# A change to a kernel

A Trainium2 kernel in raw Bass. Each change is traced through the code before it is run; then its result is given, and at the end why.

## The inputs

From the reference program:

~~~python
D_MODEL = 1024
BATCH = 1
SEQ = 256
DEPTH = 1
CHUNK = 64
HGRN_HEADS = 4
HGRN_DK = 128
HGRN_DV = 128
HGRN_WIDTH = HGRN_HEADS * HGRN_DK
HGRN_VWIDTH = HGRN_HEADS * HGRN_DV
HGRN_BLOCK = 16
HGRN_F_MIN = 1e-30
MLA_HEADS = 4
MLA_Q_RANK = 256
MLA_KV_RANK = 128
MLA_NOPE = 128
MLA_ROPE = 64
MLA_V = 128
MLA_QK = MLA_NOPE + MLA_ROPE
ROPE_THETA = 10000.0
Q_BLOCK = 128
MASK_VALUE = -1e30
S5_GROUPS = 32
S5_GROUP_CH = 16
S5_STATE = 64
S5_WIDTH = S5_GROUPS * S5_GROUP_CH
S5_DT_MIN = 0.001
S5_DT_MAX = 0.1
LRU_WIDTH = 512
LRU_BLOCKS = 8
LRU_BLOCK_W = LRU_WIDTH // LRU_BLOCKS
LRU_CONV = 4
LRU_C = 8.0
N_BRANCH = 4
BRANCH_WIDTH = 512
N_EXPERTS = 32
TOP_K = 4
EXPERT_FF = 1024
SWIGLU_ALPHA = 1.702
SWIGLU_LIMIT = 7.0
EXPERT_BLOCK = 256
DEEPNORM_ALPHA = (2.0 * DEPTH) ** 0.25
DEEPNORM_BETA = (8.0 * DEPTH) ** -0.25
LN_EPS = 1e-5
RMS_EPS = 1e-6
D_IN = sum(IN_SPLITS)
IN_OFFSETS = tuple(int(v) for v in np.cumsum(IN_SPLITS)[:-1])
~~~

The reference program's inputs, by name, type and shape:

~~~text
x: float32 [1, 256, 1024]
positions: int32 [1, 256]
w_in: float32 [1, 1024, 8128]
b_gate: float32 [1, 4, 1024]
hgrn_lb_logits: float32 [1, 512]
hgrn_norm_w: float32 [1, 512]
mla_q_norm_w: float32 [1, 256]
mla_wq_b: float32 [1, 256, 768]
mla_kv_norm_w: float32 [1, 128]
mla_wkv_b: float32 [1, 128, 1024]
s5_a_re: float32 [1, 32, 64]
s5_a_im: float32 [1, 32, 64]
s5_log_dt: float32 [1, 32]
s5_b_re: float32 [1, 32, 64, 16]
s5_b_im: float32 [1, 32, 64, 16]
s5_c_re: float32 [1, 32, 16, 64]
s5_c_im: float32 [1, 32, 16, 64]
s5_d: float32 [1, 32, 16]
s5_w_glu: float32 [1, 512, 512]
s5_b_glu: float32 [1, 512]
lru_conv_w: float32 [1, 4, 512]
lru_conv_b: float32 [1, 512]
lru_wa: float32 [1, 8, 64, 64]
lru_ba: float32 [1, 512]
lru_wx: float32 [1, 8, 64, 64]
lru_bx: float32 [1, 512]
lru_a_param: float32 [1, 512]
w_branch: float32 [1, 4, 512, 1024]
w_out: float32 [1, 1024, 1024]
ln1_w: float32 [1, 1024]
ln1_b: float32 [1, 1024]
ln2_w: float32 [1, 1024]
ln2_b: float32 [1, 1024]
router_w: float32 [1, 1024, 32]
router_b: float32 [1, 32]
moe_w1: float32 [1, 32, 1024, 2048]
moe_b1: float32 [1, 32, 2048]
moe_w2: float32 [1, 32, 1024, 1024]
moe_b2: float32 [1, 32, 1024]
~~~

## The kernel

This version passes the check below. Parts that the changes do not touch are left out, as marked.

~~~python
from contextlib import ExitStack
import numpy as np
import concourse.bass as bass
from concourse import mybir
ALU = mybir.AluOpType
ACT = mybir.ActivationFunctionType
F32 = mybir.dt.float32
I32 = mybir.dt.int32
U8 = mybir.dt.uint8
U32 = mybir.dt.uint32
X = mybir.AxisListType.X
P = 128
SEQ = 256
D = 1024
KD = D // P
TH = SEQ // P
HEADS = 4
# ... lines 18 to 27 left out
NE = 32
TOPK = 4
FF = 1024
CAP = 64
# ... lines 32 to 35 left out
LIMIT, SWA = 7.0, 1.702
# ... lines 37 to 46 left out
SLOT = 2048
R1 = 8
NU = 6
NW1 = 4
UNIT = 2 * SLOT
DOUBLE = 2 * UNIT
NDBL = 5
ROUND = 5
# ... lines 55 to 72 left out
STREAM = weight_stream()
PROJ = [c for c in STREAM if c[0] in COL]
NPAIR = NE // 2
# ... lines 76 to 79 left out
COMB_BANK = (6, 7, 2, 3)
LOGIT_BANK = (4, 4)
RANK_BANK = (6, 5)
def encoder_layer(nc, A, out, dbg=None):
    with ExitStack() as ctx:
        def sb(name, shape, dt=F32):
            return ctx.enter_context(nc.sbuf_tensor(name, shape, dt))
        def sem(name):
            return ctx.enter_context(nc.semaphore(name))
        banks = ctx.enter_context(nc.psum_tensor("banks", [P, 8, 512], F32))
        bank = [banks[:, i, :] for i in range(8)]
# ... lines 91 to 94 left out
        ident = sb("ident", [P, P])
# ... lines 96 to 98 left out
        earlier = sb("earlier", [P, P])
# ... lines 100 to 104 left out
        iota = sb("iota", [P, SEQ])
# ... lines 106 to 200 left out
        g1, g2, g3 = m(512), m(512), m(512)
        ln_w, ln_b = at(m.o, D), at(m.o + D, D)
        actT = m(4, P)
        y_pair = m(D)
        wselT = m(2, P)
        wsel = m(2, P)
        sel = m(2, 2 * CAP)
        esel = m(CAP)
        logits = m(2, NE)
        wfull, rank = m(2, NE + 1), m(2, NE + 1)
        member = m(2, NE)
        top = m(2, 8)
        b2_all = m(D)
        cmp = at(cmp_at, NITEM, 96)
        wTd = m(2, P)
        rb = m(NE)
        rw = m(KD, NE)
        item_off = m(NITEM)
        item_ef = m(NITEM)
        cand = m(3, 96)
        counts = logits[:, 0, :]
# ... lines 222 to 230 stand in the diff
            s_psum smax_ready sexp_ready p_norm pT_psum pT_ready o_psum o_evac lbe_req lbe_ready lv_ready lv_psum lv_used mask_in hs_clear cross_ready
            ho_psum ho_sq hss_psum yA_ready merge_psum merge_used acc_ready xres_in ln_in sum_ready x_hat_ready cols_in rw_summed rw_const_psum rw_const_ready member_ready counts_ready nmr_ready
            hT_psum hT_act rw_in logit_psum rs_req rs_ready rb_in b_in topexp_req topexp_ready route_ready rank_psum wT_psum wT_ready esel_ready sel_ready sel_first mix_psum xg_first xg_psum xg_part expert_chunk_used gmin_ready sig_ready act_ready at_psum at_ready ypair_vec ypair_act
            wsel_ready wselT_psum wselT_ready comb_psum comb_used ln2_in out_ready out_sent v_chain f_chain a_chain g_chain items_ready spilled reloaded
            """.split()
        S = {n: sem(n) for n in names}
        def v_(name, i=0, n=1):
            return vec[:, VR[name] + i:VR[name] + i + n]
        turn = R1 // 2 - (len(STREAM) - 4)
        slot_of = {c: (i + turn) % R1 for i, c in enumerate(STREAM)}
        assert [slot_of[("wo", i)] for i in range(4)] == [4, 5, 6, 7]
        pieces = 2
        first_in = [sem(f"first_in{i}") for i in range(pieces)]
# ... lines 244 to 276 left out
        def double_source(e, d):
            if d < 2:
                return w1[e, 512 * d:512 * d + 512, :].rearrange("(p k) n -> p (k n)", k=4)
            return w2[e]
        def unit_source(e, c):
            return double_source(e, c // 2)[:, UNIT * (c % 2):UNIT * (c % 2) + UNIT]
        def place(d):
            return (d + NDBL - 1) % NDBL * DOUBLE
        def unit_at(m):
# ... lines 286 to 291 stand in the diff
            def load(e, c):
                sp.dma_start(unit_at(e * NU + c), unit_source(e, c)).then_inc(unit_landed[c], 16)
            def load_half(m):
                sp.dma_start(unit_at(m), unit_source(m // NU, m % NU)).then_inc(double_landed[m // 2 - NU // 2], 16)
            x_rows = A["xT"].rearrange("p (k t) -> p k t", k=KD)
            shape, src = chunk_source(STREAM[0])
            first = slot(slot_of[STREAM[0]], *shape)
            for i in range(pieces):
                ks = slice(KD // pieces * i, KD // pieces * (i + 1))
                sp.dma_start(xT[:, ks, :], x_rows[:, ks, :]).then_inc(first_in[i], 16)
                sp.dma_start(first[:, ks, :], src[:, ks, :]).then_inc(first_in[i], 16)
            for i, c in enumerate(STREAM):
                if i == 0:
                    continue
                if c == ("wo", 0):
                    sp.wait_ge(S["cross_ready"], 1)
                    load(0, 0)
                if i >= R1:
                    sp.wait_ge(S["chunk_used"], i - R1 + 1)
                shape, src = chunk_source(c)
                sp.dma_start(slot(slot_of[c], *shape), src).then_inc(landed[i % R1], 16)
            sp.wait_ge(S["yA_ready"], 2)
            load(0, 1)
            sp.wait_ge(S["chunk_used"], used_up("wb", 1, 1))
            load(0, 2)
            sp.wait_ge(S["chunk_used"], used_up("wb", 0, 1))
            load(0, 3)
            sp.wait_ge(S["acc_ready"], 4)
# ... lines 320 to 322 left out
            sp.wait_ge(S["chunk_used"], used_up("wo", 1))
            load_half(7)
            sp.wait_ge(S["chunk_used"], used_up("wo", 3))
            load_half(8)
            load_half(9)
            for m in range(2 * NDBL, 3 * NU):
                sp.wait_ge(S["expert_chunk_used"], m - 2 * NDBL + 1)
                load_half(m)
            def load_double(p, k):
                sp.wait_ge(S["expert_chunk_used"], p * (2 * NU) + (3 * NU + 2 * k - 2 * NDBL + 2))
                sp.dma_start(store[:, bass.ds(place(p * NU + (3 * NU // 2 + k)), DOUBLE)], double_source(p * 2 + (3 + k // 3), k % 3)).then_inc(double_landed[k], 16)
            with sp.Fori(0, NPAIR - 3) as p:
                for k in range(NU):
# ... lines 336 to 347 stand in the diff
            sp.wait_ge(S["items_ready"], 1)
            n_items = sp.value_load(item_e[0:1, NITEM:NITEM + 1], min_val=0, max_val=NITEM)
            with sp.If(n_items > 0):
                with sp.Fori(0, n_items) as j:
                    e = sp.value_load(item_e[0:1, bass.ds(j, 1)], min_val=0, max_val=NE - 1)
                    for c in range(NU):
                        sp.wait_ge(S["expert_chunk_used"], j * NU + NE * NU)
                        sp.dma_start(unit_at(LAST + c), unit_source(e, c)).then_inc(unit_landed[c], 16)
            sp.wait_ge(S["out_ready"], 1)
            sp.dma_start(out[0][0:P, :], y_acc[:, 0, :]).then_inc(S["out_sent"], 16)
            for dh in range(2):
                sp.wait_ge(S["out_ready"], 2 + dh)
                sp.dma_start(out[0][P:2 * P, 512 * dh:512 * dh + 512], y_acc[:, 1, 512 * dh:512 * dh + 512]).then_inc(S["out_sent"], 16)
            sp.wait_ge(S["out_sent"], 48)
        @block.gpsimd
        def _(pool):
# ... lines 364 to 370 left out
            link(nc.gpsimd.affine_select(out=ident[:, :], in_=ident[:, :], compare_op=ALU.not_equal, fill=1.0,
                                         base=0, pattern=[[-1, P]], channel_multiplier=1))
# ... lines 373 to 375 left out
            nc.gpsimd.iota(iota_i[:, :], pattern=[[1, SEQ]], base=0, channel_multiplier=0).then_inc(S["iota_ready"], 1)
            link(nc.gpsimd.memset(blockmask[:, :], 1.0))
            link(nc.gpsimd.affine_select(out=blockmask[:, :], in_=blockmask[:, :], compare_op=ALU.is_ge, fill=0.0,
                                         base=0, pattern=[[-16, 8]], channel_multiplier=1))
            link(nc.gpsimd.affine_select(out=blockmask[:, :], in_=blockmask[:, :], compare_op=ALU.is_ge, fill=0.0,
                                         base=15, pattern=[[16, 8]], channel_multiplier=-1))
            link(nc.gpsimd.memset(headmask[:, :], 1.0))
            link(nc.gpsimd.affine_select(out=headmask[:, :], in_=headmask[:, :], compare_op=ALU.is_ge, fill=0.0,
                                         base=0, pattern=[[-32, HEADS]], channel_multiplier=1))
            link(nc.gpsimd.affine_select(out=headmask[:, :], in_=headmask[:, :], compare_op=ALU.is_ge, fill=0.0,
                                         base=31, pattern=[[32, HEADS]], channel_multiplier=-1))
            link(nc.gpsimd.memset(earlier[:, :], 1.0))
            nc.gpsimd.affine_select(out=earlier[:, :], in_=earlier[:, :], compare_op=ALU.is_gt, fill=0.0,
                                    base=0, pattern=[[1, P]], channel_multiplier=-1).then_inc(S["const_ready"], 1)
# ... lines 390 to 394 left out
        def _(act):
# ... lines 396 to 403 left out
            for tile_, src in ((wa, "lru_wa"), (wx, "lru_wx")):
                act.dma_start(tile_[:, :, :].rearrange("p a b -> p (a b)"), A[src]).then_inc(S["lru_in"], 16)
# ... lines 406 to 409 left out
            def projected(c):
# ... lines 411 to 413 left out
                act.wait_ge(S["chunk_used"], STREAM.index(c) + 1)
                return bank[i % 2]
            def evac_gate(n):
                b = projected(("gl", n))
                for j in range(2):
                    ins = nc.scalar.activation(merge_gate[:, 2 * n + j, :], b[:, j * SEQ:(j + 1) * SEQ], ACT.Sigmoid,
                                               bias=v_("bgate", 2 * n + j))
# ... lines 421 to 429 left out
            nc.scalar.activation(small[:, 364:368], small[:, 360:364], ACT.Exp, scale=-1.0).then_inc(S["expa_ready"], 1)
# ... lines 431 to 438 left out
            for i in range(2):
                b = projected(("su", i))
                nc.scalar.activation(su[:, 2 * i:2 * i + 2, :].rearrange("p a b -> p (a b)"), b[:, :], ACT.Copy).then_inc(S["proj_evac"], 1)
            for i in range(4):
                act.wait_ge(S["gate_psum"], i + 1)
                nc.scalar.activation(lr_r[:, i, :], bank[3 + i][:, 0:SEQ], ACT.Sigmoid, bias=v_("ba", i)).then_inc(S["gate_act"], 1)
                nc.scalar.activation(lr_i[:, i, :], bank[3 + i][:, SEQ:], ACT.Sigmoid, bias=v_("bx", i)).then_inc(S["gate_act"], 1)
            act.wait_ge(S["sp_ready"], 1)
            act.wait_ge(S["gate_act"], 8)
            for i in range(4):
                nc.scalar.activation(lr_t[:, i, :], lr_r[:, i, :], ACT.Tanh, scale=small[:, 380 + i:381 + i]).then_inc(S["lru_exp"], 1)
                nc.scalar.activation(lx[:, i, 0:SEQ], lr_r[:, i, :], ACT.Exp, scale=small[:, 384 + i:385 + i]).then_inc(S["lru_exp"], 1)
            act.wait_ge(S["lru_exp"], 8)
            for i in range(4):
                nc.scalar.activation(lr_r[:, i, :], lr_r[:, i, :], ACT.Exp, scale=small[:, 376 + i:377 + i]).then_inc(S["lru_exp"], 1)
# ... lines 454 to 457 left out
            nc.scalar.activation(cq_s.rearrange("p a b -> p (a b)"), b[:, :], ACT.Copy).then_inc(S["proj_evac"], 1)
            for i in range(4):
                act.wait_ge(S["prep_psum"], i + 1)
                dst = (bT[:, 0], bT[:, 1], cT[:, 0], cT[:, 1])[i]
                nc.scalar.activation(dst.rearrange("p a b -> p (a b)"), bank[3 + i][:, :], ACT.Copy, scale=-1.0 if i == 3 else 1.0)\
                    .then_inc(S["prep_evac"], 1)
            def trig(q):
                act.wait_ge(S["f_ready"], q + 1)
                s, c = sinT[q % 2].rearrange("p a b -> p (a b)"), cosT[q % 2].rearrange("p a b -> p (a b)")
                nc.scalar.activation(s, s, ACT.Sin, scale=TWO_PI_LOW).then_inc(S["trig_ready"], 1)
                nc.scalar.activation(c, c, ACT.Sin, scale=-TWO_PI_LOW, bias=half_pi[:, 0:1]).then_inc(S["trig_ready"], 1)
# ... lines 469 to 480 left out
            def evac_decay(i):
                b = projected(("hf", i))
                nc.scalar.activation(hg_f[:, 512 * i:512 * i + 512], b[:, :], ACT.Sigmoid)
                nc.scalar.activation(hg_k[:, 512 * i:512 * i + 512], b[:, :], ACT.Sigmoid, scale=-1.0).then_inc(S["proj_evac"], 1)
# ... lines 485 to 489 left out
            nc.scalar.activation(ckv, b[:, 0:SEQ], ACT.Copy).then_inc(S["proj_evac"], 1)
            evac_decay(0)
            root(rst.rearrange("p a b -> p (a b)"), 1)
            for i in range(4):
                if i == 0:
                    act.wait_ge(S["glu_psum"], 1)
                if i == 2:
                    act.wait_ge(S["chunk_used"], STREAM.index(("wglu", 0)) + 1)
# ... lines 498 to 502 left out
            for n in range(6):
                if n < 5:
                    act.wait_ge(S["mla_psum"], n + 1)
                else:
                    act.wait_ge(S["chunk_used"], STREAM.index(("wkv", 0)) + 1)
                dst = (qn[:, 0:2], qn[:, 2:4], kn[:, 0:2], kn[:, 2:4], vv[:, 0], vv[:, 1])[n]
                if n < 4:
                    dst = dst.rearrange("p a b -> p (a b)")
                nc.scalar.activation(dst, bank[(6, 7, 5, 6, 7, 5)[n]][:, :], ACT.Copy).then_inc(S["mla_evac"], 1)
# ... lines 512 to 516 left out
            for n in range(8 + 2):
# ... lines 518 to 524 left out
                if n >= 1 and n - 1 < 8:
# ... lines 526 to 528 left out
                    nc.scalar.activation(probsT[i % 2][:, 0:nk, :].rearrange("p a b -> p (a b)"), bank[5][:, 0:nk * P], ACT.Copy).then_inc(S["pT_ready"], 1)
                if n >= 2 and n % 2 == 1:
                    h = (n - 3) // 2
                    act.wait_ge(S["o_psum"], h + 1)
                    nc.scalar.activation(yT[:, 1, h, :], bank[7][:, 0:SEQ], ACT.Copy).then_inc(S["o_evac"], 1)
# ... lines 534 to 558 left out
            act.dma_start(b2_all[0:NE, :], A["moe_b2"]).then_inc(S["b_in"], 16)
            def x_hat(half):
                for k in range(4):
                    ins = nc.scalar.activation(rows_apart(h_tok[:, half, :], k), every_second(x_res[:, half, :], k), ACT.Identity,
                                               scale=norm1[:, half, 14:15], bias=norm1[:, half, 15:16])
                ins.then_inc(S["x_hat_ready"], 1)
            def turned(r):
# ... lines 566 to 579 left out
            def gathered(g, first=False):
                act.wait_ge(S["xg_first"], g + 1)
                for k in range(KD):
                    if k == 4:
                        act.wait_ge(S["xg_psum"], g + 1)
                    src = first_place(k) if first else bank[2 + k // 4][:, (k % 4) * P:(k % 4 + 1) * P]
                    ins = nc.scalar.activation(xg[:, k, :], src, ACT.Identity,
                                               scale=ln1_cols[:, 2 * KD + k:2 * KD + k + 1], bias=ln1_cols[:, 3 * KD + k:3 * KD + k + 1])
                    if k % 2:
                        ins.then_inc(S["xg_part"], 1)
            def weights(m_):
                act.wait_ge(S["wselT_psum"], m_ + 1)
                nc.scalar.activation(wselT.rearrange("p a b -> p (a b)"), bank[7][:, 0:256], ACT.Copy).then_inc(S["wselT_ready"], 1)
            def expert(n, u, weights_of=None, gather_next=None):
                act.wait_ge(S["gmin_ready"], n + 1)
                nc.scalar.activation(g3, g1, ACT.Sigmoid, scale=SWA).then_inc(S["sig_ready"], 1)
                if weights_of is not None:
                    weights(weights_of)
                act.wait_ge(S["at_psum"], n + 1)
                nc.scalar.activation(actT.rearrange("p a b -> p (a b)"), bank[5][:, :], ACT.Copy).then_inc(S["at_ready"], 1)
                if gather_next is not None:
                    gathered(gather_next)
                act.wait_ge(S["expert_chunk_used"], n * NU + NU)
                nc.scalar.activation(y_pair[64 * u:64 * u + 64, 0:512], bank[4][0:64, :], ACT.Copy).then_inc(S["ypair_act"], 1)
            gathered(0, first=True)
            act.wait_ge(S["topexp_req"], 1)
            for half in range(2):
                nc.scalar.activation(wfull[:, half, 0:NE], logits[:, half, :], ACT.Exp, bias=small[:, 232 + half:233 + half]).then_inc(S["topexp_ready"], 1)
            act.wait_ge(S["wT_psum"], 1)
# ... lines 609 to 619 stand in the diff
                with act.Fori(0, n_items) as j:
                    gathered(j + NPAIR)
                    expert(j + NE, 0, j + NPAIR)
            for half in range(2):
                root(small[:, 314:315], 6 + half)
        @block.tensor
        def _(pe):
            mm = nc.tensor.matmul
            st = [0]
            pj = [0]
            def chunk(c):
                i = st[0]
                assert STREAM[i] == c, (STREAM[i], c)
                st[0] += 1
                pe.wait_ge(landed[i % R1], need[c])
# ... lines 635 to 705 left out
            for i in range(4):
                for q in range(4):
                    src = b_exp[:, i, 4 * q:4 * q + 4, :].rearrange("p a b -> p (a b)") if i < 2 else c_exp[:, i - 2, q, :]
# ... lines 709 to 754 left out
            pe.wait_ge(S["proj_evac"], PROJ.index(("ckv", 0)) + 1)
# ... lines 756 to 831 left out
            for n in range(1, 8):
                level(n - 1)
                scores(n)
                c, part = filler[n]
# ... lines 836 to 899 left out
            def bias(n):
                pe.wait_ge(S["esel_ready"], n + 1)
                for i in range(2):
                    for ct in range(2):
                        r = NE * (2 * i + ct)
                        mm(bank[i][64 * ct:64 * ct + 64, :], esel[r:r + NE, :], b1_all[r:r + NE, :], start=True, stop=False, tile_position=(r, 64 * ct))
# ... lines 906 to 942 left out
            last.then_inc(S["xg_psum"], 1)
            def gather(g, ks, cols=2 * CAP):
                if ks[0] == 0:
                    pe.wait_ge(S["sel_ready"], g + 1)
                for k in ks:
                    for half in range(2):
                        last = mm(bank[2 + k // 4][:, (k % 4) * P:(k % 4) * P + cols], h_tok[:, half, k * P:k * P + P], sel[:, half, 0:cols],
                                  start=half == 0, stop=half == 1)
                    if k == 3:
                        last.then_inc(S["xg_first"], 1)
                    elif k == KD - 1:
                        last.then_inc(S["xg_psum"], 1)
            def add_sum(i):
                half, dh = i // 2, i % 2
                return mm(bank[COMB_BANK[i]][:, :], ident[:, :], y_acc[:, half, 512 * dh:512 * dh + 512], start=True, stop=False)
            def first_unit(c):
                pe.wait_ge(unit_landed[c], 16)
# ... lines 960 to 972 stand in the diff
                def unit(c):
                    k = 3 * u + c // 2
                    if c % 2 == 0:
                        pe.wait_ge(double_landed[k], p * 16 + 32)
                    return unit_at(2 * (r * NU + NU // 2 + k) + c % 2)
                return unit
            def first_layer(unit, u, g, last_expert=False, first=False, gather_of=None, combine_of=None):
                col = u * CAP
                for c in range(NW1):
                    pe.wait_ge(S["xg_part"], g * NW1 + c + 1)
# ... lines 983 to 989 stand in the diff
                        gather(gather_of, (2 * c - 4, 2 * c - 3))
                    if combine_of is not None and c >= 2:
                        combine(combine_of, combine_of * 2 + 2, P, (c - 2,))
                    w = unit(c).rearrange("p (k n) -> p k n", k=2)
                    if c < NW1 - 1:
                        for kk in range(2):
                            for i in range(2):
                                for ct in range(2):
                                    last = mm(bank[i][64 * ct:64 * ct + 64, :], xg[:, 2 * c + kk, col:col + CAP],
                                              w[:, kk, i * FF + ct * 512:i * FF + ct * 512 + 512], start=False, stop=False)
                    else:
                        for i in range(2):
                            for kk in range(2):
                                for ct in range(2):
                                    last = mm(bank[i][64 * ct:64 * ct + 64, :], xg[:, 2 * c + kk, col:col + CAP],
                                              w[:, kk, i * FF + ct * 512:i * FF + ct * 512 + 512], start=False, stop=kk == 1)
# ... lines 1006 to 1024 stand in the diff
                    fh = c - NW1
                    for j in range(4):
                        for dh in range(2):
                            last = mm(bank[4][64 * dh:64 * dh + 64, :], actT[:, j, 64 * fh:64 * fh + 64], w[:, j, 512 * dh:512 * dh + 512],
                                      start=(fh, j) == (0, 0), stop=(fh, j) == (1, 3))
                    last.then_inc(S["expert_chunk_used"], 1)
            def weights(m_, rows_=P):
                if rows_ == P:
                    pe.wait_ge(S["comb_used"], m_ * 4 + 4)
                    pe.wait_ge(S["wsel_ready"], m_ + 1)
# ... lines 1035 to 1041 stand in the diff
                    pe.wait_ge(S["ypair_vec"], n)
                    pe.wait_ge(S["comb_used"], m_ * 4 + 4)
# ... lines 1044 to 1050 stand in the diff
                last.then_inc(S["rank_psum"], 1)
                pe.wait_ge(S["route_ready"], 1)
                for half in range(2):
                    last = nc.tensor.transpose(bank[7][0:NE, half * P:half * P + P], wfull[:, half, 0:NE], ident[:, :])
                last.then_inc(S["wT_psum"], 1)
            def second_bias():
                pe.wait_ge(S["wT_ready"], 1)
                pe.wait_ge(S["counts_ready"], 1)
                for i in range(4):
                    half, dh = i // 2, i % 2
                    mm(bank[COMB_BANK[i]][:, :], wTd[0:NE, half, :], b2_all[0:NE, 512 * dh:512 * dh + 512], start=True, stop=True).then_inc(S["comb_psum"], 1)
# ... lines 1062 to 1086 stand in the diff
                pe.wait_ge(S["spilled"], 1)
                with pe.Fori(0, n_items) as j:
                    bias(j + NE)
                    pe.wait_ge(S["comb_used"], j * 4 + (NPAIR + 1) * 4)
                    gather(j + NPAIR, range(KD), CAP)
                    weights(j + NPAIR, CAP)
                    first_layer(item_unit(j), 0, j + NPAIR)
                    second_layer(item_unit(j), j + NE)
                    combine(j + NPAIR, j + NE + 1, CAP, range(4))
                pe.wait_ge(S["comb_used"], n_items * 4 + (NPAIR + 1) * 4)
                for i in range(4):
                    half, dh = i // 2, i % 2
                    ins = mm(bank[COMB_BANK[i]][:, :], ident[:, :], y_acc[:, half, 512 * dh:512 * dh + 512], start=True, stop=True)
                ins.then_inc(S["reloaded"], 1)
        @block.vector
        def _(dve):
            V = nc.vector
            vc = [0]
            base = [0]
            tail = [False]
            fc = [0]
            def link(ins):
# ... lines 1109 to 1115 left out
                dve.wait_ge(S["v_chain"], base[0] + vc[0])
            def inverse_root(dst, src, eps, nth):
                link(V.tensor_scalar(dst, src, eps, None, ALU.add))
                V.reciprocal(dst, dst).then_inc(S["rs_req"], 1)
# ... lines 1120 to 1123 left out
            V.tensor_copy(iota[:, :], iota_i[:, :]).then_inc(S["iota_read"], 1)
# ... lines 1125 to 1294 left out
            dve.wait_ge(S["proj_evac"], PROJ.index(("ckv", 0)) + 1)
# ... lines 1296 to 1311 left out
            def decays(i):
                dve.wait_ge(S["proj_evac"], PROJ.index(("hf", i)) + 1)
# ... lines 1314 to 1322 left out
            dve.wait_ge(S["chunk_used"], STREAM.index(("wq", 0)) + 1)
# ... lines 1324 to 1353 left out
            def merge(br, j):
# ... lines 1355 to 1358 left out
                else:
                    dve.wait_ge(S["chunk_used"], STREAM.index(("wb", br, j // 2)) + 1)
                gate = merge_gate[:, 8 * br + 2 * j:8 * br + 2 * j + 2, :].rearrange(flat)
                dst = acc[:, 2 * j:2 * j + 2, :].rearrange(flat)
                V.tensor_tensor(dst if u < 4 else m_tmp, bank[3 + u % 2][:, :], gate, ALU.mult).then_inc(S["merge_used"], 1)
# ... lines 1364 to 1373 left out
            def scale(l):
# ... lines 1375 to 1395 left out
            dve.wait_ge(S["proj_evac"], PROJ.index(("hq", 1)) + 1)
# ... lines 1397 to 1434 left out
            V.tensor_scalar(esel, ones[:, 0:CAP], expert_mask[:, 0:1], None, ALU.mult).then_inc(S["esel_ready"], 1)
            def residual(half, dh):
                x = x_res[:, half, 512 * dh:512 * dh + 512]
                V.scalar_tensor_tensor(x, x, ALPHA, bank[MIX_BANK[half][dh]][:, :], ALU.mult, ALU.add).then_inc(S["sum_ready"], 1)
                dve.wait_ge(S["sum_ready"], 2 * half + dh + 1)
# ... lines 1440 to 1467 left out
            parts = hT[:, 0, :].rearrange("p (k e) -> p k e", e=NE)
# ... lines 1469 to 1486 left out
            dve.wait_ge(S["chunk_used"], len(STREAM))
# ... lines 1488 to 1505 left out
            V.memset(wfull[:, :, NE:NE + 1], 0.0).then_inc(S["route_ready"], 1)
# ... lines 1507 to 1511 left out
            def bias_row(e):
                V.tensor_scalar(esel, ones[:, 0:CAP], expert_mask[:, bass.ds(e, 1)], None, ALU.mult).then_inc(S["esel_ready"], 1)
            def select(p):
                for half in range(2):
                    for u in range(2):
                        ins = V.tensor_scalar(sel[:, half, u * CAP:(u + 1) * CAP], iota[:, 1:CAP + 1], rank[:, half, bass.ds(p * 2 + u, 1)], None, ALU.is_equal)
                ins.then_inc(S["sel_ready"], 1)
            def weigh(p):
                for half in range(2):
                    for u in range(2):
                        ins = V.tensor_scalar(wsel[:, half, u * CAP:(u + 1) * CAP], iota[:, 1:CAP + 1], rank[:, half, bass.ds(p * 2 + u, 1)],
                                              wfull[:, half, bass.ds(p * 2 + u, 1)], ALU.is_equal, ALU.mult)
                ins.then_inc(S["wsel_ready"], 1)
            def select_item(e, off):
                bias_row(e)
                for half in range(2):
# ... lines 1528 to 1540 stand in the diff
                if esel_next is not None:
                    bias_row(esel_next)
            def second_out(n, u):
                dve.wait_ge(S["expert_chunk_used"], n * NU + NU)
                V.tensor_copy(y_pair[64 * u:64 * u + 64, 512:1024], bank[4][64:128, :]).then_inc(S["ypair_vec"], 1)
            def combine(m_, first=False):
                for i in range(4):
                    half, dh = i // 2, i % 2
                    dst = y_acc[:, half, 512 * dh:512 * dh + 512]
                    dve.wait_ge(S["comb_psum"], m_ * 4 + i + 1)
                    if first:
                        ins = V.scalar_tensor_tensor(dst, dst, ALPHA, bank[COMB_BANK[i]][:, :], ALU.mult, ALU.add)
                    else:
                        ins = V.tensor_tensor(dst, dst, bank[COMB_BANK[i]][:, :], ALU.add)
                    ins.then_inc(S["comb_used"], 1)
# ... lines 1556 to 1558 left out
            dve.wait_ge(S["at_psum"], 1)
# ... lines 1560 to 1566 left out
            for dst, expert_code in ((item_ef, True), (item_off, False)):
                for b in range(3):
                    link(V.tensor_scalar(code[:, :, b:b + 1], iota[:, 0:NE].unsqueeze(2), 1.0 if expert_code else 0.0,
                                         0.0 if expert_code else float(CAP * (b + 1)), ALU.mult, ALU.add))
                link(V.tensor_scalar(small[:, 340:356], iota[:, 0:NITEM], 1.0, None, ALU.add))
                link(V.tensor_tensor(cmp, cand[:, 1, :].unsqueeze(1).to_broadcast([P, NITEM, 96]),
                                     small[:, 340:356].unsqueeze(2).to_broadcast([P, NITEM, 96]), ALU.is_equal))
                link(V.tensor_tensor(cmp, cmp, cand[:, 2, :].unsqueeze(1).to_broadcast([P, NITEM, 96]), ALU.mult))
                link(V.tensor_reduce(dst, cmp, X, ALU.add))
            link(V.tensor_copy(item_e[0:1, 0:NITEM], item_ef[0:1, :]))
            V.tensor_copy(item_e[0:1, NITEM:NITEM + 1], small[0:1, 507:508]).then_inc(S["items_ready"], 1)
# ... lines 1578 to 1584 stand in the diff
                swiglu(p * 2 + 1, 1, p * 2 + 2)
                second_out(p * 2 + 1, 1)
                swiglu(p * 2 + 2, 0, p * 2 + 3)
                dve.wait_ge(S["comb_used"], p * 4 + 4)
                combine(p + 1)
                dve.wait_ge(S["wselT_psum"], p + 1)
# ... lines 1591 to 1599 stand in the diff
            with dve.If(n_items > 0):
                for i in range(4):
                    half, dh = i // 2, i % 2
                    dve.wait_ge(S["comb_psum"], NPAIR * 4 + i + 1)
                    V.tensor_copy(y_acc[:, half, 512 * dh:512 * dh + 512], bank[COMB_BANK[i]][:, :]).then_inc(S["comb_used"], 1)
# ... lines 1605 to 1611 stand in the diff
                    second_out(j + NE, 0)
                    dve.wait_ge(S["comb_used"], j * 4 + (NPAIR + 1) * 4)
                    combine(j + NPAIR + 1)
                    dve.wait_ge(S["comb_used"], j * 4 + (NPAIR + 2) * 4)
                dve.wait_ge(S["reloaded"], 1)
            assert vc[0] - before == 4, vc[0] - before
            dve.wait_ge(S["ln2_in"], 32)
            tail[0] = True
            for half in range(2):
                st_ = small[:, 300:312].rearrange("p (a b) -> p a b", a=2)
                total = banks[:, COMB_BANK[2 * half]:COMB_BANK[2 * half] + 2, :]
                y = y_acc[:, half, :].rearrange("p (a b) -> p a b", a=2)
                for dh in range(2):
                    dve.wait_ge(S["comb_psum"], NPAIR * 4 + 2 * half + dh + 1)
# ... lines 1626 to 1697 left out
~~~

## The check

Each version is built for the chip and then run in the instruction-level simulator with its race detector on. The run must end, and the outputs must be finite and agree with the reference within bounds. A version can fail by a data race, a semaphore race, a deadlock, NaN or inf, wrong values, a read of memory that it has not written, or a refusal by the build. The simulator fills memory that was never written with NaN and refuses most reads of bytes that still belong to an earlier tile. The race detector takes semaphore waits and drains, with what follows from them, as order. Queue order serves between TensorE's matmuls and transposes, except in the row-tile case below; on another engine it does not order a compute instruction's write after an earlier compute instruction's read, whatever the distance. It also counts as data races, when nothing orders them, two engines on one PSUM bank and 32-partition quadrant, reads included; two matmuls from different row tiles of one tiling mode into one bank and quadrant; and two Pool instructions in which different Q7 cores both read or both write the same 16 partitions, the cores being counted from each operand's start partition. A wait on an engine's compute instruction covers its earlier compute instructions. Most reads of SBUF or PSUM bytes last written under another tensor's name are refused, padding included.

## Change 1, to the kernel above

~~~diff
--- before.py
+++ after.py
@@ -222,9 +222,15 @@
         top_i = sb("top_i", [P, 2, 8], U32)
         item_e = sb("item_e", [1, 32], I32)
         x_res = y_acc
+        y_last = [y_pair[:, 512 * i:512 * i + 512] for i in range(2)]
+        wsel_last = [wsel, sel]
+        wselT_last = [wselT, wTd]
+        actT_last = b2_all[:, 0:512].rearrange("p (a b) -> p a b", a=4)
         landed = [sem(f"landed{i}") for i in range(R1)]
         unit_landed = [sem(f"unit_landed{i}") for i in range(NU)]
         double_landed = [sem(f"double_landed{i}") for i in range(NU)]
+        late_landed = [sem(f"late_landed{i}") for i in range(8)]
+        stream_total = [16 * sum(1 for i in range(1, len(STREAM)) if i % R1 == c) for c in range(NW1)]
         names = """chunk_used const_ready iota_ready iota_read vec_in s5_in lru_in pos_in ones_ready s5_small s5_mag s5_theta s5_trig0 exp_ready prep_psum prep_evac f_ready trig_ready bu_psum bu_free x_ready x_used
             y_evac gelu_ready glu_psum glu_gate gate_sum yC_ready proj_evac xc_ready gate_psum gate_act absa_ready expa_ready sp_ready
             lru_exp lru_b2 lru_sqrt yD_ready cos_req cos_ready sq_ready ss_psum norm_ready mla_psum mla_evac mla_masked
@@ -286,6 +292,12 @@
             lo = place(m // 2) + UNIT * (m % 2)
             return store[:, lo:lo + UNIT]
         LAST = (NE - 1) * NU
+        TAIL = [(NE - 2, c) for c in range(NW1)] + [(NE - 1, c) for c in range(NW1)]
+        TAIL += [(e, c) for e in (NE - 2, NE - 1) for c in range(NW1, NU)]
+        def tail_at(e, c):
+            return unit_at(LAST - NU + TAIL.index((e, c)))
+        def late(e, c, j):
+            return 4 * (e - NE + 2) + 2 * (c - NW1) + j
         ln2_w, ln2_b = unit_at(LAST - 4)[:, 0:D], unit_at(LAST - 4)[:, D:2 * D]
         @block.sync
         def _(sp):
@@ -336,12 +348,14 @@
                     load_double(p, k)
             for k in range(NU // 2):
                 load_double(NPAIR - 3, k)
-            for c in range(NU):
-                sp.wait_ge(S["expert_chunk_used"], LAST - NU + c - 2 * NDBL + 1)
-                load(NE - 2, c)
-            for c in range(NU):
-                sp.wait_ge(S["expert_chunk_used"], LAST + c - 2 * NDBL + 1)
-                sp.dma_start(unit_at(LAST + c), unit_source(NE - 1, c)).then_inc(double_landed[c], 16)
+            for i, (e, c) in enumerate(TAIL):
+                sp.wait_ge(S["expert_chunk_used"], LAST - NU + i - 2 * NDBL + 1)
+                if c < NW1:
+                    sp.dma_start(tail_at(e, c), unit_source(e, c)).then_inc(unit_landed[c] if e == NE - 2 else landed[c], 16)
+                else:
+                    for j in range(2):
+                        part = slice(SLOT * j, SLOT * j + SLOT)
+                        sp.dma_start(tail_at(e, c)[:, part], unit_source(e, c)[:, part]).then_inc(late_landed[late(e, c, j)], 16)
             sp.wait_ge(S["expert_chunk_used"], LAST - 3)
             sp.dma_start(ln2_w, A["ln2_w"].to_broadcast([P, D])).then_inc(S["ln2_in"], 16)
             sp.dma_start(ln2_b, A["ln2_b"].to_broadcast([P, D])).then_inc(S["ln2_in"], 16)
@@ -609,11 +623,28 @@
             nc.scalar.activation(wTd[0:NE].rearrange("p a b -> p (a b)"), bank[7][0:NE, 0:2 * P], ACT.Copy).then_inc(S["wT_ready"], 1)
             nc.scalar.activation(small[:, 505:506], half_pi[:, 0:1], ACT.Sigmoid)
             expert(0, 0)
-            with act.Fori(0, NPAIR - 1) as p:
+            with act.Fori(0, NPAIR - 2) as p:
                 expert(p * 2 + 1, 1, p, p + 1)
                 expert(p * 2 + 2, 0)
-            weights(NPAIR - 1)
-            expert(NE - 1, 1)
+            expert(NE - 3, 1, NPAIR - 2, NPAIR - 1)
+            def sigmoid(n):
+                act.wait_ge(S["gmin_ready"], n + 1)
+                nc.scalar.activation(g3, g1, ACT.Sigmoid, scale=SWA).then_inc(S["sig_ready"], 1)
+            def turned_act(n, dst):
+                act.wait_ge(S["at_psum"], n + 1)
+                nc.scalar.activation(dst.rearrange("p a b -> p (a b)"), bank[5][:, :], ACT.Copy).then_inc(S["at_ready"], 1)
+            def second_out(i, src):
+                act.wait_ge(S["expert_chunk_used"], LAST + 4 + 2 * i)
+                nc.scalar.activation(y_last[i][:, 0:256], src[:, 0:256], ACT.Copy).then_inc(S["ypair_act"], 1)
+            sigmoid(NE - 2)
+            turned_act(NE - 2, actT)
+            act.wait_ge(S["wselT_psum"], NPAIR)
+            nc.scalar.activation(wselT_last[0].rearrange("p a b -> p (a b)"), bank[7][:, 0:256], ACT.Copy)
+            nc.scalar.activation(wselT_last[1].rearrange("p a b -> p (a b)"), bank[7][:, 256:512], ACT.Copy).then_inc(S["wselT_ready"], 1)
+            sigmoid(NE - 1)
+            turned_act(NE - 1, actT_last)
+            second_out(0, bank[4])
+            second_out(1, bank[0])
             act.wait_ge(S["items_ready"], 1)
             n_items = act.value_load(item_e[0:1, NITEM:NITEM + 1], min_val=0, max_val=NITEM)
             with act.If(n_items > 0):
@@ -960,13 +991,13 @@
                 return unit_at(c)
             def last_but_one_unit(c):
                 pe.wait_ge(unit_landed[c], 32)
-                return unit_at(LAST - NU + c)
+                return tail_at(NE - 2, c)
             def last_unit(c):
-                pe.wait_ge(double_landed[c], (NPAIR + 1) * 16 if c < NU // 2 else NPAIR * 16)
-                return unit_at(LAST + c)
+                pe.wait_ge(landed[c], stream_total[c] + 16)
+                return tail_at(NE - 1, c)
             def item_unit(j):
                 def unit(c):
-                    pe.wait_ge(unit_landed[c], j * 16 + 48)
+                    pe.wait_ge(unit_landed[c], j * 16 + (48 if c < NW1 else 32))
                     return unit_at(LAST + c)
                 return unit
             def pair_unit(p, r, u):
@@ -983,7 +1014,14 @@
                     if first and c == NW1 - 1:
                         counts_and_weights()
                     if last_expert and c == 1:
-                        weights(NPAIR - 1)
+                        last_weights()
+                    if last_expert and c == 2:
+                        add_sum(2)
+                        add_sum(0)
+                    if last_expert and c == 3:
+                        pe.wait_ge(S["wselT_ready"], NPAIR)
+                        add_sum(3)
+                        add_sum(1)
                     if gather_of is not None and c >= 2:
                         if c == 2:
                             pe.wait_ge(S["comb_used"], gather_of * 4)
@@ -1006,19 +1044,15 @@
                             if i == 0:
                                 last.then_inc(S["gate_sum"], 1)
                     last.then_inc(S["expert_chunk_used"], 1)
-            def second_layer(unit, n, bias_next=None, last_expert=False):
-                if last_expert:
-                    add_sum(2)
-                    add_sum(0)
+            def turn_act(n):
                 pe.wait_ge(S["act_ready"], n + 1)
                 for j in range(4):
                     last = nc.tensor.transpose(bank[5][:, j * P:j * P + P], g1[:, j * P:j * P + P], ident[:, :])
                 last.then_inc(S["at_psum"], 1)
+            def second_layer(unit, n, bias_next=None):
+                turn_act(n)
                 if bias_next is not None:
                     bias(bias_next)
-                if last_expert:
-                    pe.wait_ge(S["wselT_ready"], NPAIR)
-                    add_sum(3)
                 pe.wait_ge(S["at_ready"], n + 1)
                 for c in range(NW1, NU):
                     w = unit(c).rearrange("p (k n) -> p k n", k=4)
@@ -1035,7 +1069,34 @@
                 for half in range(2):
                     last = nc.tensor.transpose(bank[7][0:rows_, half * P:half * P + P], wsel[:, half, 0:rows_], ident[:, :])
                 last.then_inc(S["wselT_psum"], 1)
-            def combine(m_, n, rows_, parts, on_sum=False):
+            def second_half_unit(i, c, j, turned, b):
+                pe.wait_ge(late_landed[late(NE - 2 + i, c, j)], 16)
+                w = tail_at(NE - 2 + i, c).rearrange("p (k n) -> p k n", k=4)
+                fh = c - NW1
+                for k in (2 * j, 2 * j + 1):
+                    for dh in range(2):
+                        last = mm(b[64 * dh:64 * dh + 64, :], turned[:, k, 64 * fh:64 * fh + 64], w[:, k, 512 * dh:512 * dh + 512],
+                                  start=(fh, k) == (0, 0), stop=(fh, k) == (1, 3))
+                if j:
+                    last.then_inc(S["expert_chunk_used"], 1)
+            def last_weights():
+                pe.wait_ge(S["comb_used"], NPAIR * 4)
+                pe.wait_ge(S["wsel_ready"], NPAIR)
+                for i in range(2):
+                    for half in range(2):
+                        last = nc.tensor.transpose(bank[7][:, (2 * i + half) * P:(2 * i + half + 1) * P], wsel_last[i][:, half, :], ident[:, :])
+                last.then_inc(S["wselT_psum"], 1)
+            def last_combine(i):
+                pe.wait_ge(S["ypair_act"], NE - 1 + i)
+                pe.wait_ge(S["ypair_vec"], NE - 1 + i)
+                for half in range(2):
+                    for dh in range(2):
+                        r = 64 * dh
+                        last = mm(bank[COMB_BANK[2 * half + dh]][:, :], wselT_last[i][r:r + 64, half, :], y_last[i][r:r + 64, :],
+                                  start=False, stop=i == 1, tile_position=(r, 0))
+                        if i == 1:
+                            last.then_inc(S["comb_psum"], 1)
+            def combine(m_, n, rows_, parts):
                 if parts[0] == 0:
                     pe.wait_ge(S["wselT_ready"], m_ + 1)
                     pe.wait_ge(S["ypair_act"], n)
@@ -1044,7 +1105,7 @@
                 for i in parts:
                     half, dh = i // 2, i % 2
                     mm(bank[COMB_BANK[i]][:, :], wselT[0:rows_, half, :], y_pair[0:rows_, 512 * dh:512 * dh + 512],
-                       start=not on_sum, stop=True).then_inc(S["comb_psum"], 1)
+                       start=True, stop=True).then_inc(S["comb_psum"], 1)
             def counts_and_weights():
                 for half in range(2):
                     last = mm(bank[6][:, 0:NE], ones[:, :], member[:, half, :], start=half == 0, stop=half == 1)
@@ -1062,25 +1123,37 @@
             first_layer(first_unit, 0, 0, first=True)
             second_bias()
             second_layer(first_unit, 0, 1)
-            def pair(p, r, second_unit):
+            def pair(p, r, second_unit, final=False):
                 first_layer(pair_unit(p, r, 0), 1, p, gather_of=p + 1)
                 weights(p)
                 gather(p + 1, range(4, KD))
                 second_layer(pair_unit(p, r, 0), p * 2 + 1, p * 2 + 2)
                 first_layer(second_unit, 0, p + 1, combine_of=p)
                 combine(p, p * 2 + 2, P, (2, 3))
-                second_layer(second_unit, p * 2 + 2, p * 2 + 3)
+                if not final:
+                    second_layer(second_unit, p * 2 + 2, p * 2 + 3)
             with pe.Fori(0, (NPAIR - 1) // ROUND - 1) as q:
                 for r in range(ROUND):
                     p = q * ROUND + r
                     pair(p, r, pair_unit(p, r, 1))
             for r in range(ROUND):
                 p = NPAIR - 1 - ROUND + r
-                pair(p, r, pair_unit(p, r, 1) if r < ROUND - 1 else last_but_one_unit)
+                pair(p, r, pair_unit(p, r, 1) if r < ROUND - 1 else last_but_one_unit, final=r == ROUND - 1)
+            turn_act(NE - 2)
+            bias(NE - 1)
             first_layer(last_unit, 1, NPAIR - 1, last_expert=True)
-            second_layer(last_unit, NE - 1, last_expert=True)
-            add_sum(1)
-            combine(NPAIR - 1, NE, P, range(4), on_sum=True)
+            pe.wait_ge(S["at_ready"], NE - 1)
+            for c, j in ((NW1, 0), (NW1, 1), (NW1 + 1, 0)):
+                second_half_unit(0, c, j, actT, bank[4])
+            turn_act(NE - 1)
+            second_half_unit(0, NW1 + 1, 1, actT, bank[4])
+            pe.wait_ge(S["at_ready"], NE)
+            second_half_unit(1, NW1, 0, actT_last, bank[0])
+            second_half_unit(1, NW1, 1, actT_last, bank[0])
+            last_combine(0)
+            second_half_unit(1, NW1 + 1, 0, actT_last, bank[0])
+            second_half_unit(1, NW1 + 1, 1, actT_last, bank[0])
+            last_combine(1)
             pe.wait_ge(S["items_ready"], 1)
             n_items = pe.value_load(item_e[0:1, NITEM:NITEM + 1], min_val=0, max_val=NITEM)
             with pe.If(n_items > 0):
@@ -1528,13 +1601,13 @@
                     link(V.tensor_scalar(sel[:, half, 0:CAP], iota[:, 1:CAP + 1], off, rank[:, half, bass.ds(e, 1)], ALU.add, ALU.is_equal))
                     ins = V.tensor_scalar(wsel[:, half, 0:CAP], sel[:, half, 0:CAP], wfull[:, half, bass.ds(e, 1)], None, ALU.mult)
                 ins.then_inc(S["sel_ready"], 1)
-            def swiglu(n, u, esel_next=None):
+            def swiglu(n, u, esel_next=None, last_expert=False):
                 dve.wait_ge(S["gate_sum"], n + 1)
                 V.tensor_scalar(g1, bank[0][:, :], LIMIT, None, ALU.min).then_inc(S["gmin_ready"], 1)
                 dve.wait_ge(S["gmin_ready"], n + 1)
                 dve.wait_ge(S["sig_ready"], n + 1)
                 link(V.tensor_tensor(g3, g3, g1, ALU.mult))
-                dve.wait_ge(S["expert_chunk_used"], n * NU + NW1)
+                dve.wait_ge(S["expert_chunk_used"], LAST + 2 if last_expert else n * NU + NW1)
                 link(V.tensor_scalar(g2, bank[1][:, :], LIMIT, -LIMIT, ALU.min, ALU.max))
                 V.scalar_tensor_tensor(g1.rearrange("p (j q) -> p q j", j=4), g2.rearrange("p (q j) -> p q j", j=4), 1.0, g3.rearrange("p (q j) -> p q j", j=4), ALU.add, ALU.mult)\
                     .then_inc(S["act_ready"], 1)
@@ -1578,7 +1651,7 @@
             second_out(0, 0)
             dve.wait_ge(S["items_ready"], 1)
             before = vc[0]
-            with dve.Fori(0, NPAIR - 1) as p:
+            with dve.Fori(0, NPAIR - 2) as p:
                 base[0] = p * 4
                 dve.wait_ge(S["xg_psum"], p + 1)
                 select(p + 1)
@@ -1591,9 +1664,26 @@
                 weigh(p + 1)
                 second_out(p * 2 + 2, 0)
             assert vc[0] - before == 4, vc[0] - before
-            base[0] = (NPAIR - 2) * 4
-            swiglu(NE - 1, 1)
-            second_out(NE - 1, 1)
+            base[0] = (NPAIR - 3) * 4
+            dve.wait_ge(S["xg_psum"], NPAIR - 1)
+            select(NPAIR - 1)
+            swiglu(NE - 3, 1, NE - 2)
+            second_out(NE - 3, 1)
+            swiglu(NE - 2, 0, NE - 1)
+            dve.wait_ge(S["comb_used"], (NPAIR - 1) * 4)
+            combine(NPAIR - 1)
+            dve.wait_ge(S["wselT_psum"], NPAIR - 1)
+            dve.wait_ge(S["xg_psum"], NPAIR)
+            for i in range(2):
+                for half in range(2):
+                    for u in range(2):
+                        ins = V.tensor_scalar(wsel_last[i][:, half, u * CAP:(u + 1) * CAP], iota[:, 1:CAP + 1], rank[:, half, NE - 2 + i:NE - 1 + i],
+                                              wfull[:, half, NE - 2 + i:NE - 1 + i], ALU.is_equal, ALU.mult)
+            ins.then_inc(S["wsel_ready"], 1)
+            swiglu(NE - 1, 1, last_expert=True)
+            for i in range(2):
+                dve.wait_ge(S["expert_chunk_used"], LAST + 4 + 2 * i)
+                V.tensor_copy(y_last[i][:, 256:512], bank[4 * (1 - i)][:, 256:512]).then_inc(S["ypair_vec"], 1)
             dve.wait_ge(S["comb_used"], NPAIR * 4)
             n_items = dve.value_load(item_e[0:1, NITEM:NITEM + 1], min_val=0, max_val=NITEM)
             before = vc[0]
@@ -1605,7 +1695,7 @@
                 dve.wait_ge(S["comb_used"], (NPAIR + 1) * 4)
                 V.memset(small[:, 509:510], 0.0).then_inc(S["spilled"], 1)
                 with dve.Fori(0, n_items) as j:
-                    base[0] = j * 4 + (NPAIR - 2) * 4
+                    base[0] = j * 4 + (NPAIR - 3) * 4
                     e = dve.value_load(item_e[0:1, bass.ds(j, 1)], min_val=0, max_val=NE - 1)
                     select_item(e, item_off[:, bass.ds(j, 1)])
                     swiglu(j + NE, 0)
~~~

### Trace

1. Hunks in order.
 - Names: `y_last` is two 512-column halves of `y_pair`; `wsel_last` = `wsel`, `sel`; `wselT_last` = `wselT`, `wTd`; `actT_last` is in `b2_all`. Semaphores `late_landed` (8) and totals `stream_total` are new.
 - `TAIL`, `tail_at`, `late`: unit order for experts 30 and 31.
 - SP: tail loads in that order, on `unit_landed`, `landed` and `late_landed`.
 - ACT: loop of 14 trips, expert 29 peeled, experts 30 and 31 unrolled; `second_out(i, src)` copies columns 0:256.
 - PE unit functions: changed waits and item counts.
 - PE `first_layer`: `last_weights` and `add_sum` placed at c = 1, 2, 3 of expert 31.
 - PE: `turn_act`, `second_half_unit`, `last_weights`, `last_combine`; final schedule uses banks 0, 4, 5, 7 and 6, 7, 2, 3.
 - DVE: `swiglu` wait 188 for the last expert; 14-trip loop, peeled pair, `wsel_last`, copies of columns 256:512; `base` values.

2. Weight slots. LAST = 186, so TAIL unit i goes to `unit_at(180 + i)` after `expert_chunk_used` >= 171 + i. The occupant is unit 170 + i, consumed at count 171 + i. For i = 10 the occupant is TAIL[0], expert 30 unit 0, consumed at 181, and the wait is 181. PE consumes in TAIL order: expert 30 first layer 181..184, expert 31 first layer 185..188, then 189, 190, 191, 192 with one increment per unit on `if j:`. `ln2_w` at unit 182 waits 183, after that unit is read, and units up to 191 do not reuse it (192 would). Slots hold.

3. Load semaphores. `unit_landed[c]` for c < 4 is 16 from expert 0 and 32 from expert 30, matching `pe.wait_ge(unit_landed[c], 32)`; items then want 48 + 16j. For c = 4, 5 expert 30 no longer counts, and items want 32 + 16j, consistent with one earlier load (expert 0's loads of these are in left-out lines). `landed[c]` gets exactly `stream_total[c]` from STREAM indices 1 on, then 16. `late` gives 0..7, each used once with a wait of 16. A late part holds 2048 columns, which is k = 2j and 2j+1 of 1024 each, as `second_half_unit` reads. For pair 14, `double_landed[0..2]` is 32 + 13*16 + 16 = 256, and the wait is 14*16 + 32 = 256.

4. Could PE and DVE deadlock at expert 31, c = 1? `last_weights` waits `comb_used` 64 and `wsel_ready` 16. DVE reaches `combine(NPAIR - 1)` after `swiglu(NE - 2, 0, NE - 1)`, which needs `gate_sum` 31 and count 184, both issued earlier by PE. Its `comb_psum` 64 comes from `combine(p, p * 2 + 2, P, (2, 3))` with p = 14, also earlier. `wsel_ready` is 1 from before the loop (by the passing counts), 14 from the loop, 1 from the last block: 16. `xg_psum` 16 and `wselT_psum` 15 are also earlier PE work. No cycle.

5. Is `sel` overwritten while the gather reads it? `dve.wait_ge(S["xg_psum"], NPAIR)` covers gather(15), and `wselT_psum` >= 15 covers the reading of `wsel`. `wselT` is overwritten by ACT after `wselT_psum` 16, whose transposes follow PE's combine(14); matmuls complete in program order. `wTd` was last read by `second_bias`. Both duplicated 64-column halves of each `wsel_last` are written in full.

6. Reuse of g1, g3 and banks 0, 1, 5. `bias(NE - 1)` waits `esel_ready` 32, issued by DVE after its reads of banks 0 and 1. DVE rewrites g1 only after `gate_sum` 32, later on PE than `turn_act(NE - 2)`. Bank 5 is rewritten by `turn_act(NE - 1)` after `at_ready` 31 has been waited for. Bank 0 is restarted after `at_ready` 32, which follows `act_ready` 32 and so DVE's min read. All ordered.

7. Combine arithmetic. Rows 64*dh of bank 4 hold output half dh for 64 slots. `last_combine` multiplies rows r = 64*dh by weights on the same rows and adds into bank `COMB_BANK[2 * half + dh]`. Each of banks 6, 7, 2, 3 receives only one row tile, so no two row tiles meet in a bank and quadrant. `add_sum` opens each group with start=True before any row-tiled matmul. In flags and value the sum is right.

8. DVE link count: the loop traces 4 links, runs 14 times, and 56 = 52 + 4 agrees with `base[0] = (NPAIR - 3) * 4`. Item base j*4 + 52 follows likewise. `ypair_act` and `ypair_vec` reach 30, then 31 and 32, as `last_combine` wants; the first item wants 33. Consistent.

9. Evacuation of the second layer, expert 30. ACT does `act.wait_ge(S["expert_chunk_used"], LAST + 4 + 2 * i)` and reads `src[:, 0:256]` with src = `bank[4]`: all 128 partitions, columns 0:256. DVE does `dve.wait_ge(S["expert_chunk_used"], LAST + 4 + 2 * i)` and reads `bank[4 * (1 - i)][:, 256:512]`, which for i = 0 is bank 4: all 128 partitions, columns 256:512. Is the split still across quadrants? The unchanged path has ACT on `bank[4][0:64, :]` and DVE on `bank[4][64:128, :]`, quadrants 0, 1 against 2, 3. The new path divides by column, so both engines touch all four quadrants of one bank. The Trainium skill's PSUM page says a ScalarE read and a VectorE read of one bank and quadrant collide even at disjoint columns, and that the hardware does not arbitrate.

10. Does any wait order the two reads? Before its read, ACT has waited `at_psum` 32, which follows DVE's `act_ready` 32, an instruction before DVE's copy. DVE's copy increments `ypair_vec`, which ACT never waits for; ACT's copy increments `ypair_act`, which DVE never waits for. PE waits for both only in `last_combine(0)`, after both reads. Both engines are released by count 190, so nothing orders the pair.

11. The same for i = 1: ACT reads `bank[0][:, 0:256]` and DVE `bank[4 * 0][:, 256:512]`, both after 192, again with no order between them. ACT's copy from bank 4 against PE is clean: PE works on bank 0 until `last_combine(0)`, which waits for that copy. The `y_pair` writes are disjoint by column, and old reads of `y_pair` ended with combine(14).

12. Weighing. Counts, slots, weights and the new accumulation all close, so no hang or wrong sum is met earlier. The unordered ScalarE and VectorE reads of bank 4, then of bank 0, in shared quadrants lie on the unconditional path and do not depend on routing. The race detector counts reads against reads, so the forecast is a PSUM bank conflict, first at bank 4 for expert 30's output.

Verdict before the run: it fails with a data race (chance of passing: 4 in 100).

### Result

The version failed with a data race.

~~~text
PsumBankConflict: PSUM bank conflict (core 0): Activation READ(banks) and the earlier DVE READ(banks) both use PSUM bank 4, partitions 0-31, and nothing orders them: the earlier instruction is DVE instruction #903 and engine Activation is only synchronized with DVE instructions through #902.
Prior Instruction I-5498 : DVE TensorCopy wait:S[expert_chunk_used]>=190 out=[dt.float32@store_set+48896:[[52672, 128], [1, 256]]] in=[dt.float32@banks_set+2304:[[4096, 128], [1, 256]]]  update:S[ypair_vec]++1
Current Instruction I-823 : ACT Activation wait:S[expert_chunk_used]>=190 out=[dt.float32@store_set+48640:[[52672, 128], [1, 256]]] in=[dt.float32@banks_set+2048:[[4096, 128], [1, 256]], 0, 1, 0] func=ActivationFunctionType.Copy  update:S[ypair_act]++1
~~~

## Trying a fix

Steps 9 to 11 found it. DVE #903 reads bank 4 columns 256:512, `I-823` columns 0:256, both released at `expert_chunk_used` 190. The i = 1 copies repeat it on bank 0. Splitting by partition separates quadrants without another wait.

~~~diff
--- before.py
+++ after.py
@@ -636,5 +636,5 @@
             def second_out(i, src):
                 act.wait_ge(S["expert_chunk_used"], LAST + 4 + 2 * i)
-                nc.scalar.activation(y_last[i][:, 0:256], src[:, 0:256], ACT.Copy).then_inc(S["ypair_act"], 1)
+                nc.scalar.activation(y_last[i][0:64, :], src[0:64, :], ACT.Copy).then_inc(S["ypair_act"], 1)
             sigmoid(NE - 2)
             turned_act(NE - 2, actT)
@@ -1684,5 +1684,5 @@
             for i in range(2):
                 dve.wait_ge(S["expert_chunk_used"], LAST + 4 + 2 * i)
-                V.tensor_copy(y_last[i][:, 256:512], bank[4 * (1 - i)][:, 256:512]).then_inc(S["ypair_vec"], 1)
+                V.tensor_copy(y_last[i][64:128, :], bank[4 * (1 - i)][64:128, :]).then_inc(S["ypair_vec"], 1)
             dve.wait_ge(S["comb_used"], NPAIR * 4)
             n_items = dve.value_load(item_e[0:1, NITEM:NITEM + 1], min_val=0, max_val=NITEM)
~~~

ACT takes quadrants 0 and 1, DVE quadrants 2 and 3, for banks 4 and 0 alike. Together they still fill every element of `y_last[i]`, and the semaphore counts stay. Some `y_pair` bytes change writer, but `combine(14)` waited for the old writers and precedes count 190, so those writes are ordered. The remaining risk is a second fault hidden behind this stop, in the new tail or in left-out lines. Chance of passing: 87 in 100.

The patched version passed the check.

The run confirms that a split by partition clears the conflict at bank 4, and that the patched version passes in the simulator; it was not run on a chip. The patch cures the fault and adds no order: the two copies may still overlap, and only the column split is given up. The bank 0 pair, mended too, was not tested alone. Whether that run entered the item branch under `n_items > 0`, which depends on the routing, is not printed.

## Why change 1 failed

The check and the Trainium skill's PSUM page both give the rule: two engines may not use one bank and 32-partition quadrant at once, reads included. The passing kernel left its two copies unordered too, but `bank[4][0:64, :]` and `bank[4][64:128, :]` kept them in different quadrants. On a chip, by that page, overlapping reads raise `PSUM_COLLISION` and mostly return wrong data (not run).

The trace in hindsight. The forecast before the first run was right. Steps 9 and 10 decided it, and they hold: a column split across all quadrants, and no wait between the two copies.

Step 3 rested on left-out lines for expert 0's units 4 and 5, and step 4 for the first `wsel_ready`. The patched version's pass bears out step 4 for the simulator, along with the new combine and tail schedule; it bears out step 3's item counts only if that run entered the item branch. The message does not name the bank 0 pair of step 11; by the printed lines it is the same fault, and the patched version no longer has it.

To carry over. When a change re-divides PSUM accesses between two engines, reads included, check that their parts lie in different banks or 32-partition quadrants, or that waits or drains order them, directly or through another engine; disjoint columns of one bank and quadrant do not separate them.
